# A change to a kernel

A Trainium2 kernel in raw Bass. Each change is traced through the code before it is run; then its result is given, and at the end why.

## The inputs

From the reference program:

~~~python
D_MODEL = 1024
BATCH = 1
SEQ = 256
DEPTH = 1
CHUNK = 64
D_RNN = 1280
H_RNN = 16
RNN_BLOCK = D_RNN // H_RNN
CONV_A = 4
LRU_C = 8.0
H_ATT = 16
HEAD_DIM = 64
D_ATT = H_ATT * HEAD_DIM
Q_BLOCK = 128
D_FF = 3 * D_MODEL
CONV_F = 3
N_BRANCH = 2
D_IN = 2 * D_RNN + 3 * D_ATT + H_ATT + N_BRANCH * D_MODEL
RMS_EPS = 1e-6
DEPTH_2 = 2
N_MIXERS = 2
N_A_LAYERS = (DEPTH_2 + 1) // 2
N_B_LAYERS = DEPTH_2 // 2
HGRN_EXPAND = 128
HGRN_HEADS = D_MODEL // HGRN_EXPAND
HGRN_FDIM = HGRN_HEADS * HGRN_EXPAND
HGRN_IDIM = D_MODEL // HGRN_HEADS
HGRN_CHUNK = 64
ATTN_HEADS = 8
ATTN_HEAD_DIM = D_MODEL // ATTN_HEADS
MOBA_BLOCK = 256
MOBA_TOPK = 3
MOBA_QCHUNK = 32
REL_BUCKETS = 32
REL_MAX_DISTANCE = 1024
D_FF_2 = -(-(8 * D_MODEL) // (3 * 256)) * 256
_drawn_inputs = setup_inputs
def setup_inputs(seed=0):
    out = dict(first_inputs(seed))
    for name, value in second_inputs(seed + 1).items():
        if name != "x":
            out[name + "_2"] = value
    return out
def setup_inputs(seed=0):
    import zlib
    import numpy as np
    out = dict(_drawn_inputs(seed))
    spreads = {}
    factors = {'b_rg_a': 8.0,
     'b_rg_x': 8.0,
     'b_merge': 8.0,
     'conv_f_b': 5.976,
     'norm_mix_2': 6.742,
     'norm_ffn_2': 4.567,
     'hgrn_lb_logits_2': 8.0,
     'hgrn_out_norm_2': 8.0,
     'final_norm_2': 2.832}
    for name, (base, spread) in spreads.items():
        noise = np.random.default_rng([zlib.crc32(name.encode()), seed]).standard_normal(out[name].shape)
        drawn = base * np.exp(spread * noise) if base else spread * noise
        out[name] = __import__('jax').numpy.asarray(drawn.astype(out[name].dtype))
    for name, factor in factors.items():
        out[name] = (out[name] * factor).astype(out[name].dtype)
    return out
~~~

## The kernel

This version passes the check below. Parts that the changes do not touch are left out, as marked.

~~~python
from contextlib import ExitStack
import concourse.bass as bass
from concourse import mybir
F32 = mybir.dt.float32
F32R = mybir.dt.float32r
I32 = mybir.dt.int32
ACT = mybir.ActivationFunctionType
ALU = mybir.AluOpType
AX = mybir.AxisListType
P = 128
S = 256
D = 1024
C = D // P
D_RNN = 1280
R = D_RNN // P
RNN_BLOCK = 80
H_FOX, DH_FOX = 16, 64
H_MOBA, DH_MOBA = 8, 128
BUCKETS = 32
F1 = 3 * D // P
F2 = 2816 // P
# ... lines 22 to 27 stand in the diff
HI_AHEAD, LO_AHEAD = 4, 3
PHASES = [("xa", R, R), ("v", C, C), ("gates", 8, 0), ("ga", R, R), ("qk", 2 * C, 2 * C), ("sa", C, C), ("sb", C, C),
          ("pa", R, C), ("pb", C, C), ("wo", C, C), ("up", 2 * F1, 2 * F1), ("down", F1, C),
          ("hf", C, C), ("hq", C, C), ("hi", C, C), ("hg", C, C), ("ho", C, C),
          ("up1", 2 * F2, 2 * F2), ("down1", 24, C), ("mv", C, C), ("mqk", 2 * C, 2 * C), ("mo", C, C),
          ("up2", 2 * F2, 2 * F2), ("down2", 24, C)]
PART, TILE = {}, {}
_p = _t = 0
for _name, _parts, _tiles in PHASES:
    PART[_name], TILE[_name] = _p, _t
# ... lines 38 to 49 left out
LEVELS = 8
UNITS = 82
def build(nc, stream, par_d, x_d, wf_d, table_d, onehot_d, ident_d, mask_d, lmask_d, out_d):
    scr = nc.dram_tensor("bias_rows", [H_MOBA, P, EXT], F32, kind="Internal")
    row = nc.dram_tensor("bias_row", [H_MOBA, EXT], F32, kind="Internal")
    with ExitStack() as ctx:
        def sb(name, shape, dt=F32):
            return ctx.enter_context(nc.sbuf_tensor(name, shape, dt))
        def sem(name):
            return ctx.enter_context(nc.semaphore(name))
        raw = sb("raw", [P, RING, BLK * P])
        w_hi = sb("w_hi", [P, RING, BLK * P], F32R)
        w_lo = sb("w_lo", [P, RING, BLK * P], F32R)
        h_hi = sb("h_hi", [P, C, S], F32R)
        h_lo = sb("h_lo", [P, C, S], F32R)
        u_hi = sb("u_hi", [P, F1, S], F32R)
# ... lines 66 to 72 stand in the diff
        wf = sb("wf", [P, C * H_FOX])
        att_s = sb("att_s", [P, 2, EXT])
        att_pt = sb("att_pt", [P, 2, EXT])
        stat_s = sb("att_stat", [P, 2, 8])
        ncum = sb("ncum", [H_FOX, S])
        cum_t = sb("cum_t", [P, 2, H_FOX])
        bank = [ctx.enter_context(nc.psum_tensor(f"bank{i}", [P, 512], F32)) for i in range(8)]
        def flat(ap):
            return ap.rearrange("p u t -> p (u t)")
        X = F[:, 52:60, :]
        RSTD = F[:, 81, :]
        SQT, ACC, SQL = F[:, 24, :], F[:, 25, :], F[:, 26, :]
        M = F[:, 12:20, :]
        SQ, HT = F[:, 60:68, :], F[:, 32:40, :]
# ... lines 87 to 92 left out
        WF_HI, WF_LO = (u[:, 2 * R + 2, 0:C * H_FOX] for u in (u_hi, u_lo))
        CUM_TWO, EYE_R = u_hi[:, 2 * R, :], u_hi[:, 2 * R + 1, 0:H_FOX]
        CUM_HI, CUM_LO = u_hi[0:H_FOX, 2 * R, :], u_hi[32:32 + H_FOX, 2 * R, :]
        SGA, SGB = F[:, 44:52, :], F[:, 52:60, :]
        RG, IG, ASQ = F[:, 60:70, :], F[:, 70:80, :], F[:, 48:50, :]
        PRA, PRB = F[:, 70:78, :], F[:, 0:8, :]
        UB, YB, GB, PB, GR = F[:, 0:4, :], F[:, 4:8, :], F[:, 8:10, :], F[:, 10:12, :], F[:, 0:2, :]
        FG, CUM, KK, QS = F[:, 0:8, :], F[:, 8:16, :], F[:, 16:24, :], F[:, 24:32, :]
        INP, OG = F[:, 32:40, :], F[:, 40:48, :]
        LM = flat(F[:, 48:52, :]).bitcast(I32).rearrange("p (l t) -> p l t", l=LEVELS)
        EB = [F[:, 0:8, :], F[:, 60:68, :]]
# ... lines 104 to 110 stand in the diff
            return par[:, COLS[name] + c:COLS[name] + c + 1]
        def dcol(name, e):
            return par[:, bass.ds(e + COLS[name], 1)]
# ... lines 114 to 119 stand in the diff
        x_in = [sem(f"x_half_in{i}") for i in range(2)]
        par_in, wf_in, tab_in, cst_in, x_back, lm_in, bias_in = (
            sem(n) for n in ("par_in", "wf_in", "table_in", "const_in", "x_back", "lmask_in", "bias_in"))
        row_out, ext_out, out_done = sem("bias_row_out"), sem("bias_rows_out"), sem("out_done")
        ones_ready = sem("ones_ready")
        sq_ready, stat_done, rms_ready, rstd_ready = (
            sem(n) for n in ("square_ready", "stat_done", "rms_ready", "rstd_ready"))
        ht_ready, hh_ready, hl_ready, x_ready = sem("h_ready"), sem("h_hi_ready"), sem("h_lo_ready"), sem("x_ready")
        post_t, post_pool = sem("post_scaled"), sem("post_scaled_by_pool")
        ext_mm, ext_ready = sem("bias_rows_made"), sem("bias_rows_ready")
        act_step, dve_step, pool_step = sem("act_step"), sem("dve_step"), sem("pool_step")
        der_ready, sp_ln, lb_exp = sem("derived_ready"), sem("softplus_ln"), sem("lb_exp")
        f_mm, f_ln, cum_ready, cumt_mm, cumt_ready, cum_split, cum_zero, cum_eye, qz_zero = (
            sem(n) for n in ("f_mm", "f_ln", "cum_ready", "cum_t_mm", "cum_t_ready", "cum_split", "cum_zeroed", "head_rows",
                             "queries_zeroed"))
        tap_done, taps_done, xch_ready, xcl_ready = (
            sem(n) for n in ("tap_done", "taps_done", "xc_hi_ready", "xc_lo_ready"))
        gates_evac, ix_done, tanh_done, decay_done, gain_done, root_done, scan_done, ya_done, yah, yal = (
            sem(n) for n in ("gates_evac", "ix_done", "tanh_done", "decay_done", "gain_done", "root_done",
                             "scan_done", "ya_done", "ya_hi_ready", "ya_lo_ready"))
        s_mm, s_evac, mx_done, negmax, exp_done, rsum_done, p_ready, pt_mm, pt_copied, pv_mm, y_hi, y_lo = (
            sem(n) for n in ("scores_mm", "scores_evac", "max_done", "negmax_ready", "exp_done", "rsum_ready",
                             "probs_ready", "probs_t_mm", "probs_t_copied", "pv_mm", "y_hi_ready", "y_lo_ready"))
        merged, mh, ml = sem("merged"), sem("merged_hi"), sem("merged_lo")
        pair_free, gate_ready, uh_ready, ul_ready = (
# ... lines 145 to 161 stand in the diff
        block = ctx.enter_context(nc.Block())
        def lin(i, m, c):
            return c if isinstance(i, int) else i * m + c
        class Chain:
# ... lines 166 to 176 left out
        LAST_BY_ACT = ["post", "post2", "final"]
# ... lines 178 to 185 left out
        def _(sp):
# ... lines 187 to 193 left out
            def load(i, c):
                sp.wait_ge(lo_ready, lin(i, RING, c) - RING + 1)
                src = (stream[bass.ds(lin(i, RING, c), 1), :, :].rearrange("o p f -> p (o f)")
# ... lines 197 to 204 left out
        def _(act):
            A = nc.scalar.activation
            def hi(i, m, c):
                if isinstance(i, int) and c >= PARTS:
                    return
                slot = c % RING
                act.wait_ge(landed[slot], lin(i, 16 * m // RING, 16 * (c // RING + 1)))
                A(w_hi[:, slot, :], raw[:, slot, :], ACT.Copy).then_inc(hi_ready, 1)
            def multiplied(c, i=0, m=0):
                act.wait_ge(part_done, lin(i, m, c + 1))
            def out_of(t):
                return bank[t % BANKS][:, 0:S]
            def rms(norm, columns=False):
                act.wait_ge(stat_done, NORMS[norm] + 1)
                A(RSTD, bank[4][:, 0:S], ACT.Sqrt, scale=1.0 / D, bias=der[:, D_EPS:D_EPS + 1]).then_inc(rms_ready, 1)
                if columns:
                    A(RCOL, bank[4][:, S:S + 2], ACT.Sqrt, scale=1.0 / D,
                      bias=der[:, D_EPS:D_EPS + 1]).then_inc(col_rms, 1)
# ... lines 223 to 242 left out
            for p in range(R // 2):
# ... lines 244 to 246 left out
                for t in pair:
                    act.wait_ge(evacuated, TILE["xa"] + t + 1)
                    A(XC[:, t, :], XA[:, t, :], ACT.Identity, scale=col("conv_w", 3 * R + t),
                      bias=col("conv_b", t)).then_inc(xc_tap, 1)
# ... lines 251 to 281 left out
            def token_pair(name, n, dst, scale):
                multiplied(PART[name] + n + 1)
                for tok in range(2):
                    src = out_of(TILE[name] + n + tok)
                    A(dst[:, 4 * tok + n // 2, :], src, ACT.Copy, scale=scale[:, tok:tok + 1]).then_inc(evacuated, 1)
                for j in range(2):
                    hi(0, 0, PART[name] + n + j + HI_AHEAD)
# ... lines 289 to 340 left out
            def merge_gate(n):
                act.wait_ge(evacuated, TILE["sa"] + n + 1)
                dst = (SGA if n < C else SGB)[:, n % C, :]
# ... lines 344 to 386 left out
            with act.Fori(0, 2 * F1 // 4) as i:
                A(touch, touch, ACT.Gelu_apprx_tanh)
                for p in range(2):
# ... lines 390 to 393 left out
                    for j in (2 * p, 2 * p + 1):
                        A(YB[:, j, :], UB[:, j, :], ACT.Identity, scale=dcol("fconv_w", i * 4 + (2 * 2 * F1 + j)),
                          bias=dcol("fconv_b", i * 4 + j)).then_inc(u_conv, 1)
# ... lines 397 to 400 left out
            for j in range(F1):
                multiplied(PART["down"] + j)
                if j == F1 - 1:
                    A(SQL, out_of(TILE["down"] + j // 3), ACT.Square).then_inc(last_sq, 1)
                if j % 3 == 2:
                    A(M[:, j // 3, :], out_of(TILE["down"] + j // 3), ACT.Copy).then_inc(evacuated, 1)
# ... lines 407 to 413 left out
            rms("n0")
            for t in range(C):
                act.wait_ge(evacuated, TILE["hf"] + t + 1)
                A(FG[:, t, :], FG[:, t, :], ACT.Sigmoid).then_inc(f_raw, 1)
                multiplied(PART["hf"] + t)
                hi(0, 0, PART["hf"] + t + HI_AHEAD)
            for t in range(C):
# ... lines 421 to 461 stand in the diff
                    if j < per * C - 1:
                        hi(0, 0, PART[name] + j + HI_AHEAD)
                    if j % per == per - 1:
                        split(norm, j // per)
                hi(0, 0, PART[name] + per * C - 1 + HI_AHEAD)
            def swiglu(name):
                with act.Fori(0, 2 * F2 // 4) as i:
                    A(touch, touch, ACT.Silu)
                    for j in range(4):
                        multiplied(PART[name] + j, i, 4)
                        if j % 2:
# ... lines 473 to 484 stand in the diff
                split("f0", j)
            hi(0, 0, PART["ho"] + C - 1 + HI_AHEAD)
            rms("f0")
            swiglu("up1")
            feed("down1", 3, "n1")
            rms("n1", columns=True)
            act.wait_ge(col_ready, 3)
# ... lines 492 to 531 left out
        def _(dve):
# ... lines 533 to 541 left out
            def multiplied(c, i=0, m=0):
                dve.wait_ge(part_done, lin(i, m, c + 1))
            def out_of(t):
                return bank[t % BANKS][:, 0:S]
            def step(name, j):
                lo(0, 0, PART[name] + j + LO_AHEAD)
            def columns(n):
                dve.wait_ge(col_mm, n)
                v.tensor_copy(RCOL, bank[4][:, S:S + 2]).then_inc(col_ready, 1)
# ... lines 551 to 557 left out
            def h_low(norm, c):
                dve.wait_ge(hh_ready, H_COUNT[norm] + c + 1)
                v.scalar_tensor_tensor(out=h_lo[:, c, :], in0=X[:, c, :], scalar=col(NEXT[norm], GAIN0[norm] + c),
                                       in1=h_hi[:, c, :].bitcast(F32), op0=ALU.mult,
                                       op1=ALU.subtract).then_inc(hl_ready, 1)
            def normed(dst, t):
                v.tensor_tensor(dst, out_of(t), RSTD, ALU.mult).then_inc(evacuated, 1)
            def add_normed(norm, gain, n0, after):
                rstd(norm)
                def scaled(c):
                    if c % 2 == 0:
                        dve.wait_ge(evacuated, TILE["wo" if norm == "post" else "down"] + c + 1)
                        v.tensor_tensor(M[:, c, :], M[:, c, :], RSTD, ALU.mult).then_inc(post_t, 1)
                scaled(0)
                for c in range(C):
# ... lines 573 to 576 left out
                    else:
                        dve.wait_ge(post_t, (n0 + c) // 2 + 1)
                    v.scalar_tensor_tensor(out=X[:, c, :], in0=M[:, c, :], scalar=col(gain, c), in1=X[:, c, :],
                                           op0=ALU.mult, op1=ALU.add).then_inc(x_ready, 1)
# ... lines 581 to 586 stand in the diff
            for c in range(C):
                h_low("mix", c)
                if c % 4 == 3:
                    lo(0, 0, c // 4)
            l0, l1 = (par[:, COLS["lb"] + C * r:COLS["lb"] + C * r + C] for r in range(2))
            chain.wait(v.tensor_tensor(der[:, D_LB:D_LB + C], l0, l1, ALU.max))
            for r, l in enumerate((l0, l1)):
                v.tensor_tensor(der[:, D_E + C * r:D_E + C * r + C], l, der[:, D_LB:D_LB + C],
                                ALU.subtract).then_inc(der_ready, 1)
# ... lines 596 to 598 left out
            v.tensor_tensor(WF_LO, wf[:, :], WF_HI.bitcast(F32), ALU.subtract).then_inc(wf_split, 1)
# ... lines 600 to 744 left out
            for t in range(C):
                last = (R * t + R - 1) // BLK
# ... lines 747 to 766 left out
            def up_pair(i, p, first=False):
# ... lines 768 to 774 left out
                for j in pair:
                    dve.wait_ge(u_conv, lin(i, 4, j + 1))
                    v.scalar_tensor_tensor(out=YB[:, j, 1:S], in0=UB[:, j, 0:S - 1],
                                           scalar=dcol("fconv_w", lin(i, 4, 2 * F1 + j)), in1=YB[:, j, 1:S],
                                           op0=ALU.mult, op1=ALU.add).then_inc(tap_done, 1)
                for j in pair:
                    dve.wait_ge(tap_done, lin(i, 4, j + 1))
                    v.scalar_tensor_tensor(out=YB[:, j, 2:S], in0=UB[:, j, 0:S - 2],
                                           scalar=dcol("fconv_w", lin(i, 4, j)), in1=YB[:, j, 2:S],
                                           op0=ALU.mult, op1=ALU.add).then_inc(taps_done, 1)
# ... lines 785 to 791 left out
            for j in range(F1):
                step("down", j)
            add_normed("post2", "ffn_post", C, "n0")
            def gate_key(t):
                dve.wait_ge(f_raw, t + 1)
                v.tensor_scalar(FG[:, t, :], FG[:, t, :], der[:, D_1LB + t:D_1LB + t + 1],
# ... lines 798 to 803 stand in the diff
                multiplied(PART["hf"] + t)
                normed(FG[:, t, :], TILE["hf"] + t)
                if t >= 1:
                    step("hf", t)
                    gate_key(t - 1)
            for t in range(C):
                multiplied(PART["hq"] + t)
                normed(QS[:, t, :], TILE["hq"] + t)
# ... lines 812 to 884 stand in the diff
                if t == C - 1:
# ... lines 886 to 891 stand in the diff
                v.tensor_tensor(X[:, t, :], X[:, t, :], M[:, t, :], ALU.add).then_inc(x_ready, 1)
                if t >= 1:
                    h_low("f0", t - 1)
            h_low("f0", C - 1)
            def add_branch(name, per, norm):
                for j in range(per * C):
                    step(name, j)
# ... lines 899 to 901 left out
                    if j % per == per - 1:
                        multiplied(PART[name] + j)
                        v.tensor_tensor(X[:, t, :], X[:, t, :], out_of(TILE[name] + t), ALU.add).then_inc(evacuated, 1)
# ... lines 905 to 966 left out
        def _(pool):
# ... lines 968 to 1024 left out
            def squares(norm, src, count, n0):
                N = C - 1 if norm in LAST_BY_ACT else C
                for c in range(N):
                    pool.wait_ge(count, n0 + c + 1)
                    if c == 0:
                        chain.wait(g.tensor_tensor(ACC, src[:, c, :], src[:, c, :], ALU.mult))
                    else:
                        chain.wait(g.tensor_tensor(SQT, src[:, c, :], src[:, c, :], ALU.mult))
                        ins = g.tensor_tensor(ACC, ACC, SQT, ALU.add)
                        if c < N - 1:
                            chain.wait(ins)
                        else:
                            ins.then_inc(acc_ready, 1)
# ... lines 1038 to 1041 left out
            def products(i, pair, pairs0, tiles_ready, t0):
# ... lines 1043 to 1049 left out
                g.tensor_tensor(dst_l, PB[:, pair:pair + 1, :], dst_h.bitcast(F32), ALU.subtract).then_inc(ul_ready, 1)
# ... lines 1051 to 1054 left out
            squares("post", M, evacuated, TILE["wo"])
            half_scaled("post")
            pair_sums("ffn")
            with pool.Fori(0, F1 // 2) as i:
                for pair in range(2):
                    products(i, pair, 0, taps_done, R)
# ... lines 1061 to 1085 stand in the diff
            for j, (a, e) in enumerate([(0, P), (P, EXT)]):
                pool.dma_start(BIAS[:, :, a:e], bass.AP(tensor=scr, offset=255 - P * j,
                               ap=[[EXT - 1, P], [P * EXT, H_MOBA], [1, e - a]])).then_inc(bias_in, 16)
            squares("n1", X, *X_SRC["n1"])
            squares("f1", X, *X_SRC["f1"])
# ... lines 1091 to 1097 left out
        def _(pe):
            mm = nc.tensor.matmul
# ... lines 1100 to 1104 left out
            def free_bank(i, m, t):
                if t >= BANKS or not isinstance(i, int):
                    pe.wait_ge(evacuated, lin(i, m, t - BANKS + 1))
            def tile(i, c, t, x_hi=h_hi, x_lo=h_lo, low=None, n0=0, blocks=range(BLK)):
                if blocks[0] == 0:
                    pe.wait_ge(lo_ready, lin(i, 4, c + 1))
                    free_bank(i, 4, t)
                for b in blocks:
                    if low is not None:
                        pe.wait_ge(low, n0 + b + 1)
                    last = three(bank[t % BANKS][:, 0:S], c % RING, b, x_hi[:, b, :], x_lo[:, b, :], b == 0,
                                 b == BLK - 1)
                if blocks[-1] == BLK - 1:
                    last.then_inc(part_done, 1)
# ... lines 1119 to 1122 left out
            def stat(norm, columns=False):
                pe.wait_ge(acc_ready, POOL_SUMS.index(norm) + 1)
                last = mm(bank[4][:, 0:S], ones[:, :], ACC, start=True, stop=norm not in LAST_BY_ACT)
                if norm in LAST_BY_ACT:
                    pe.wait_ge(last_sq, LAST_BY_ACT.index(norm) + 1)
                    last = mm(bank[4][:, 0:S], ones[:, :], SQL, start=False, stop=True)
                if columns:
                    for tok in range(2):
                        last = mm(bank[4][:, S + tok:S + tok + 1], ACC[:, tok * P:(tok + 1) * P], ones[:, 0:1],
# ... lines 1132 to 1136 left out
            def pair_stat(norm):
                for n, b in ((3, 3), (4, 5), (5, 7)):
                    pe.wait_ge(pair_sum, 5 * PAIR_SUMS.index(norm) + n)
                    last = mm(bank[4][:, 0:S], ones[:, :], SQ[:, b, :], start=(b == 3), stop=(b == C - 1))
                last.then_inc(stat_done, 1)
            def columns(norm):
                pe.wait_ge(rstd_ready, NORMS[norm] + 1)
                for tok in range(2):
                    last = mm(bank[4][:, S + tok:S + tok + 1], RSTD[0:1, tok * P:(tok + 1) * P], ones[0:1, 0:1],
                              start=True, stop=True)
                last.then_inc(col_mm, 1)
            def after_norm(norm, name, n):
# ... lines 1149 to 1151 left out
                for b in range(BLK):
                    pe.wait_ge(hl_ready, H_COUNT[norm] + b + 1)
                    for j in range(2):
                        last = three(bank[(t + j) % BANKS][:, 0:S], (c + j) % RING, b, h_hi[:, b, :], h_lo[:, b, :],
# ... lines 1156 to 1165 left out
            def token_tile(c, t, n, tok, low=None, n0=0):
                s0 = (c + n) % RING
                if tok == 0:
                    pe.wait_ge(lo_ready, c + n + 2)
                free_bank(0, 0, t + n + tok)
                out = bank[(t + n + tok) % BANKS][:, 0:S].rearrange("p (z f) -> p z f", z=2)
                ts = slice(tok * P, (tok + 1) * P)
                for b in range(BLK):
                    if low is not None:
                        pe.wait_ge(low, n0 + b + 1)
                    f = slice(b * P, (b + 1) * P)
                    mm(out, h_hi[:, b, ts], w_hi[:, s0:s0 + 2, f], start=(b == 0), stop=False)
                    mm(out, h_lo[:, b, ts], w_hi[:, s0:s0 + 2, f], start=False, stop=False)
                    last = mm(out, h_hi[:, b, ts], w_lo[:, s0:s0 + 2, f], start=False, stop=(b == BLK - 1))
                if tok == 1:
                    last.then_inc(part_done, 2)
            def down(name, KT, n0):
                for j in range(24):
# ... lines 1184 to 1187 left out
                    for b in range(min(BLK, KT - BLK * (j % 3))):
# ... lines 1189 to 1191 left out
                        last = three(bank[t % BANKS][:, 0:S], c % RING, b, u_hi[:, k, :], u_lo[:, k, :],
# ... lines 1193 to 1206 left out
            for c in range(C):
# ... lines 1208 to 1210 left out
                last = mm(out, WF_LO[:, ws], h_hi[:, c, :], start=False, stop=(c == C - 1))
# ... lines 1212 to 1217 left out
            for n in range(8):
# ... lines 1219 to 1223 left out
                for j, o in enumerate(GATE_PARTS[n % 2]):
                    out = bank[4 + 2 * (n % 2) + j // 2][:, j % 2 * S:j % 2 * S + S]
                    for k, f in enumerate(GATE_IN[o]):
                        last = three(out, c % RING, b, u_hi[:, 5 * g + f, :], u_lo[:, 5 * g + f, :], k == 0,
# ... lines 1228 to 1232 left out
            for b in range(2):
                last = nc.tensor.transpose(bank[7][:, b * H_FOX:(b + 1) * H_FOX], ncum[:, b * P:(b + 1) * P],
# ... lines 1235 to 1239 left out
            def transposes(n):
# ... lines 1241 to 1244 left out
                for j in range(3):
                    ks = slice(j * P, (j + 1) * P)
                    last = nc.tensor.transpose(bank[6][:, ks], att_s[:, b, ks], ident[:, :])
                last.then_inc(pt_mm, 1)
            def fox_scores(h):
# ... lines 1250 to 1254 left out
                for a, e, qb in ((0, P, 0), (P, EXT, 1)):
                    mm(out[:, a:e], QZ[h % 2][:, t, qb * P:(qb + 1) * P], K[:, t, 0:e - a], start=True, stop=False)
                    last = mm(out[:, a:e], sel, CUM_TWO[:, 0:e - a], start=False, stop=True)
# ... lines 1258 to 1283 left out
            tiles(PART["sb"], TILE["sb"], C)
            for t in range(C):
                for k in range(R):
# ... lines 1287 to 1293 left out
                    last = three(bank[(TILE["pa"] + t) % BANKS][:, 0:S], (PART["pa"] + n) % RING, b, u_hi[:, R + k, :],
                                 u_lo[:, R + k, :], k == 0, k == R - 1)
                    if b == BLK - 1:
                        last.then_inc(part_done, 1)
# ... lines 1298 to 1304 left out
            after_norm("ffn", "up", 2 * F1)
            down("down", F1, 0)
            stat("post2")
            keep_clock(20)
# ... lines 1309 to 1376 stand in the diff
            down("down1", F2, F1)
            for n in range(0, C, 2):
                for tok in range(2):
                    token_tile(PART["mv"], TILE["mv"], n, tok, hl_ready if n + tok == 0 else None, H_COUNT["n1"])
                    if n + tok == 0:
                        stat("n1", columns=True)
            def moba_scores(h):
                out = bank[4 + h % 2]
                pe.wait_ge(evacuated, TILE["mqk"] + 2 * h + 2)
                pe.wait_ge(s_evac, 2 * (H_FOX + h) - 2)
                mm(out[:, 0:P], MQ[:, h, 0:P], MK[:, h, 0:P], start=True, stop=True)
                mm(out[:, P:EXT], MQ[:, h, P:S], MK[:, h, :], start=True, stop=True).then_inc(s_mm, 1)
# ... lines 1389 to 1428 left out
def kernel(**inputs):
# ... lines 1430 to 1464 left out
    hq, hf, hi_, hg = (a["hgrn_w_in_2"][0][:, i * D:(i + 1) * D] for i in range(4))
# ... lines 1466 to 1468 left out
        parts_of(paired(np.concatenate([q, k], axis=1))), parts_of(sa), parts_of(sb_),
# ... lines 1470 to 1473 left out
        parts_of(mv), parts_of(paired(np.concatenate([mq, mk], axis=1))), parts_of(a["moba_w_out_2"][0]),
# ... lines 1475 to 1486 left out
    par = np.ascontiguousarray(par)
    assert par.shape == (P, NCOL)
    x_t = np.ascontiguousarray(a["x"][0].T.reshape(C, P, S).transpose(1, 0, 2))
    wf = np.ascontiguousarray(f.reshape(C, P, H_FOX).transpose(1, 0, 2).reshape(P, C * H_FOX))
    onehot = (np.arange(BUCKETS)[:, None] == bucket_of(255 - np.arange(EXT))[None, :]).astype(np.float32)
    ident = np.eye(P, dtype=np.float32)
# ... lines 1493 to 1500 stand in the diff
    nc = bacc.Bacc("TRN2", target_bir_lowering=False, num_devices=1)
    aps = [nc.dram_tensor("in_" + n, x.shape, mybir.dt.from_np(x.dtype), kind="ExternalInput").ap()
           for n, x in arrays.items()]
    out = nc.dram_tensor("out", (P, C, S), F32, kind="ExternalOutput").ap()
# ... lines 1505 to 1508 left out
~~~

## The check

Each version is built for the chip and then run in the instruction-level simulator with its race detector on. The run must end, and the outputs must be finite and agree with the reference within bounds. A version can fail by a data race, a semaphore race, a deadlock, NaN or inf, wrong values, a read of memory that it has not written, or a refusal by the build. The simulator fills memory that was never written with NaN and refuses most reads of bytes that still belong to an earlier tile.

## Change 1, to the kernel above

~~~diff
--- before.py
+++ after.py
@@ -22,6 +22,7 @@
 EPS = 1e-6
 LRU_C = 8.0
 NEG = -1.0e30
+TINY = 1.0e-18
 BLK = 8
 RING = 4
 BANKS = 4
@@ -66,7 +67,7 @@
         u_lo = sb("u_lo", [P, F1, S], F32R)
         F = sb("work", [P, UNITS, S])
         par = sb("par", [P, NCOL])
-        der = sb("derived", [P, 66])
+        der = sb("derived", [P, 67])
         ident = sb("ident", [P, P])
         mask = sb("mask", [P, EXT])
         ones = sb("ones", [P, P])
@@ -104,7 +105,8 @@
         PD = F[:, 68:76, :].rearrange("p u (z t) -> p (u z) t", z=2)
         PX = F[:, 76:80, :].rearrange("p u (z t) -> p (u z) t", z=2)
         ONES_ROW = F[:, 80, :]
-        OC, OH = F[:, 8:16, :], F[:, 16:24, :]
+        OH = F[:, 16:24, :]
+        CK, LK = KK, OG
         MQ, MK, MV = F[:, 0:8, :], F[:, 8:16, :], F[:, 32:40, :]
         BIAS = flat(F[:, 68:80, :]).rearrange("p (h e) -> p h e", h=H_MOBA)
         def col(name, c=0):
@@ -114,6 +116,7 @@
         D_SP, D_NSP, D_LB, D_1LB, D_T, D_E, D_EPS = 0, 10, 20, 28, 36, 46, 63
         touch = der[:, 62:63]
         RCOL = der[:, 64:66]
+        D_TINY = 66
         landed = [sem(f"part_landed{i}") for i in range(RING)]
         hi_ready, lo_ready = sem("hi_ready"), sem("lo_ready")
         part_done, evacuated = sem("part_done"), sem("evacuated")
@@ -145,17 +148,16 @@
             sem(n) for n in ("pair_free", "gate_ready", "u_hi_ready", "u_lo_ready"))
         f_ready, k_ready, logf_ready, hcum_ready = sem("f_ready"), sem("k_ready"), sem("logf_ready"), sem("hcum_ready")
         pd_zero, one_row = sem("pd_zeroed"), sem("ones_row_ready")
-        arg_ready, dec_ready, x_low, x_up, lev_mm, lev_sel, px_copied = (
-            sem(n) for n in ("level_arg", "level_decay", "level_keys", "level_queries", "level_mm", "level_taken",
-                             "cross_copied"))
-        o_mm, o_evac, o_gated = sem("o_mm"), sem("o_evac"), sem("o_gated")
+        arg_ready, dec_ready, x_up, lev_mm, lev_sel, px_copied = (
+            sem(n) for n in ("level_args", "level_decay", "level_queries", "level_mm", "level_taken", "cross_copied"))
+        logk_ready, ck_ready, pair_keys = sem("log_keys"), sem("keys_in_logs"), sem("neighbour_keys")
+        o_mm, o_sq, o_sum, o_gated = sem("o_mm"), sem("o_squared"), sem("o_squares_added"), sem("o_gated")
         bias_masked = sem("bias_masked")
         acc_ready, col_rms, col_ready = sem("squares_summed"), sem("column_rms"), sem("column_rstd")
         u_conv, f_raw, q_ready, og_ready = sem("conv_tap_ready"), sem("forget_sigmoid"), sem("q_ready"), sem("og_ready")
         oh_hi, oh_lo = sem("o_hi_ready"), sem("o_lo_ready")
         tap_step, col_mm, ga_normed = sem("tap_step"), sem("column_mm"), sem("ga_normed")
-        arg_up, last_sq, pair_sum, xc_tap = (
-            sem(n) for n in ("level_arg_later", "last_square", "squares_paired", "xc_tap_ready"))
+        last_sq, pair_sum, xc_tap = sem("last_square"), sem("squares_paired"), sem("xc_tap_ready")
         wf_split, f_normed, sg_ready, ht_pool, fin_scaled = (
             sem(n) for n in ("wf_split", "f_normed", "merge_gate_ready", "result_by_pool", "result_scaled"))
         square_done, b_done, gelu_done = (sem(n) for n in ("decay_squared", "b_done", "gelu_done"))
@@ -421,41 +423,47 @@
                 if t == 2:
                     act.wait_ge(k_ready, C)
                     A(CUM, FG, ACT.Ln).then_inc(logf_ready, 1)
+                    A(LK, KK, ACT.Ln, bias=der[:, D_TINY:D_TINY + 1]).then_inc(logk_ready, 1)
+                if t == 5:
+                    kodd, eodd = (flat(x).rearrange("p (n b) -> p n b", b=2)[:, :, 1:2] for x in (KK, EB[1]))
+                    A(eodd, kodd, ACT.Copy).then_inc(pair_keys, 1)
                 act.wait_ge(evacuated, TILE["hq"] + t + 1)
                 A(QS[:, t, :], QS[:, t, :], ACT.Silu).then_inc(q_ready, 1)
                 multiplied(PART["hq"] + t)
                 hi(0, 0, PART["hq"] + t + HI_AHEAD)
             A(touch, touch, ACT.Exp)
+            def level_decay(l):
+                act.wait_ge(arg_ready, 2 * (l - 1))
+                A(EB[l % 2], EB[l % 2], ACT.Exp).then_inc(dec_ready, 1)
+            def gate_tile(t):
+                multiplied(PART["hg"] + t)
+                hi(0, 0, PART["hg"] + t + HI_AHEAD)
             act.wait_ge(col_ready, 2)
-            for l in range(1, LEVELS + 1):
-                e, n = EB[l % 2], 2 * (l - 1)
-                act.wait_ge(arg_ready, l)
-                act.wait_ge(arg_up, l)
-                A(e, e, ACT.Exp).then_inc(dec_ready, 1)
-                if l == LEVELS:
-                    act.wait_ge(evacuated, TILE["hg"] + C - 2)
-                    A(OG[:, 0:C - 2, :], OG[:, 0:C - 2, :], ACT.Sigmoid).then_inc(og_ready, 1)
-                if n < C:
-                    token_pair("hi", n, INP, RCOL)
-                else:
-                    for j in range(2):
-                        if l == LEVELS and j == 1:
-                            for g in range(2):
-                                act.wait_ge(lev_mm, 4 + 2 * (LEVELS - 1) + g + 1)
-                                A(PX[:, 4 * g:4 * g + 4, :], bank[4 + g][:, :].rearrange("p (h t) -> p h t", h=4),
-                                  ACT.Copy).then_inc(px_copied, 1)
-                        multiplied(PART["hg"] + n - C + j)
-                        hi(0, 0, PART["hg"] + n - C + j + HI_AHEAD)
+            level_decay(2)
+            for n in range(0, C, 2):
+                token_pair("hi", n, INP, RCOL)
+                level_decay(3 + n // 2)
+            for t in range(0, 4, 2):
+                gate_tile(t)
+                gate_tile(t + 1)
+                level_decay(7 + t // 2)
+            gate_tile(4)
+            gate_tile(5)
+            act.wait_ge(evacuated, TILE["hg"] + C - 2)
+            A(OG[:, 0:C - 2, :], OG[:, 0:C - 2, :], ACT.Sigmoid).then_inc(og_ready, 1)
+            gate_tile(6)
+            for g in range(2):
+                act.wait_ge(lev_mm, 2 * LEVELS + g + 1)
+                A(PX[:, 4 * g:4 * g + 4, :], bank[4 + g][:, :].rearrange("p (h t) -> p h t", h=4),
+                  ACT.Copy).then_inc(px_copied, 1)
+            gate_tile(7)
             act.wait_ge(evacuated, TILE["hg"] + C)
             A(OG[:, C - 2:C, :], OG[:, C - 2:C, :], ACT.Sigmoid).then_inc(og_ready, 1)
+            A(touch, touch, ACT.Sqrt)
             for c in range(C):
-                act.wait_ge(o_mm, c + 1)
-                A(OC[:, c, :], bank[5 + c % 3][:, 0:S], ACT.Copy).then_inc(o_evac, 1)
-                if c >= 1:
-                    act.wait_ge(o_gated, c)
-                    A(u_hi[:, c - 1, :], OH[:, c - 1, :], ACT.Copy).then_inc(oh_hi, 1)
-            act.wait_ge(o_gated, C)
-            A(u_hi[:, C - 1, :], OH[:, C - 1, :], ACT.Copy).then_inc(oh_hi, 1)
+                act.wait_ge(o_gated, c + 1)
+                A(u_hi[:, c, :], OH[:, c, :], ACT.Copy).then_inc(oh_hi, 1)
+                A(SQ[:, c, :], bank[5 + c % 3][:, 0:S], ACT.Square).then_inc(o_sq, 1)
             def feed(name, per, norm):
                 for j in range(per * C):
                     multiplied(PART[name] + j)
@@ -473,12 +481,14 @@
                             act.wait_ge(evacuated, lin(i, 4, TILE[name] + j))
                             A(GB[:, j // 2, :], GR[:, j // 2, :], ACT.Silu).then_inc(gate_ready, 1)
                         hi(i, 4, PART[name] + j + HI_AHEAD)
-            for j in range(2):
+            multiplied(PART["ho"])
+            hi(0, 0, PART["ho"] + HI_AHEAD)
+            rms("o")
+            for j in (1, 2):
                 multiplied(PART["ho"] + j)
                 hi(0, 0, PART["ho"] + j + HI_AHEAD)
-            rms("o")
             for j in range(C):
-                if j >= 2:
+                if j >= 3:
                     multiplied(PART["ho"] + j)
                     if j < C - 1:
                         hi(0, 0, PART["ho"] + j + HI_AHEAD)
@@ -581,6 +591,7 @@
                     if c >= 1:
                         h_low(after, c - 1)
                 h_low(after, C - 1)
+            v.memset(der[:, D_TINY:D_TINY + 1], TINY)
             v.memset(der[:, D_EPS - 1:D_EPS + 1], EPS).then_inc(der_ready, 1)
             v.memset(ones[:, :], 1.0).then_inc(ones_ready, 1)
             dve.wait_ge(par_in, 16)
@@ -798,6 +809,9 @@
                                 der[:, D_LB + t:D_LB + t + 1], ALU.mult, ALU.add).then_inc(f_ready, 1)
                 dve.wait_ge(f_ready, t + 1)
                 v.tensor_scalar(KK[:, t, :], FG[:, t, :], -1.0, 1.0, ALU.mult, ALU.add).then_inc(k_ready, 1)
+            def halves(ap, l):
+                w = flat(ap).rearrange("p (n b) -> p n b", b=2 ** l)
+                return w[:, :, 0:2 ** (l - 1)], w[:, :, 2 ** (l - 1):]
             step("hf", 0)
             rstd("n0")
             for t in range(C):
@@ -812,73 +826,94 @@
                 step("hq", t)
                 if t == 0:
                     gate_key(C - 1)
+                if t == 1:
+                    dve.wait_ge(f_ready, C)
+                    dve.wait_ge(k_ready, C)
+                    v.tensor_tensor(halves(EB[1], 1)[0], halves(KK, 1)[0], halves(FG, 1)[1],
+                                    ALU.mult).then_inc(pair_keys, 1)
                 if t == 2:
                     dve.wait_ge(one_row, 1)
                     dve.wait_ge(logf_ready, 1)
                 for c in {2: [0, 1], 3: [2], 4: [3], 5: [4, 5], 6: [6], 7: [7]}.get(t, []):
                     v.tensor_tensor_scan(CUM[:, c, :], ONES_ROW, CUM[:, c, :], 0.0, ALU.mult,
                                          ALU.add).then_inc(hcum_ready, 1)
-            def halves(ap, l):
-                w = flat(ap).rearrange("p (n b) -> p n b", b=2 ** l)
-                return w[:, :, 0:2 ** (l - 1)], w[:, :, 2 ** (l - 1):]
-            def level_args(l):
-                low, _ = halves(CUM, l)
-                elow, _ = halves(EB[l % 2], l)
+            def level_args(l, later=True, earlier=True):
+                low, up = halves(CUM, l)
+                elow, eup = halves(EB[l % 2], l)
                 n, h = low.shape[1], low.shape[2]
                 mid = low[:, :, h - 1:h].to_broadcast([P, n, h])
                 if l >= 3:
-                    dve.wait_ge(lev_mm, 4 + 2 * (l - 2))
-                v.tensor_tensor(elow, mid, low, ALU.subtract).then_inc(arg_ready, 1)
-            def level_keys(l):
-                klow, _ = halves(KK, l)
-                elow, _ = halves(EB[l % 2], l)
-                dve.wait_ge(dec_ready, l)
-                v.tensor_tensor(elow, elow, klow, ALU.mult).then_inc(x_low, 1)
+                    dve.wait_ge(lev_mm, 2 * (l - 1))
+                if later:
+                    v.tensor_tensor(eup, up, mid, ALU.subtract).then_inc(arg_ready, 1)
+                if earlier:
+                    v.tensor_tensor(elow, mid, halves(CK, l)[0], ALU.subtract).then_inc(arg_ready, 1)
+            def level_queries(l):
+                eup = halves(EB[l % 2], l)[1]
+                dve.wait_ge(dec_ready, l - 1)
+                v.tensor_tensor(eup, eup, halves(QS, l)[1], ALU.mult).then_inc(x_up, 1)
             def take(l):
-                if l == 0:
-                    for g in range(4):
-                        dve.wait_ge(lev_mm, g + 1)
-                        v.copy_predicated(PD[:, 4 * g:4 * g + 4, :], LM[:, 0:1, :].to_broadcast([P, 4, P]),
-                                          bank[4 + g][:, :].rearrange("p (n t) -> p n t", n=4)).then_inc(lev_sel, 1)
-                    return
-                b = 2 ** l
+                b = 2 ** max(l, 1)
+                h = b // 2
+                part = slice(0, h) if l == 0 else slice(h, b)
                 for g in range(2):
-                    dve.wait_ge(lev_sel, 4 if l == 1 else 4 + 2 * (l - 2) + g + 1)
-                    dve.wait_ge(lev_mm, 4 + 2 * (l - 1) + g + 1)
-                    dst = PD[:, 8 * g:8 * g + 8, :].rearrange("p z (n b) -> p z n b", b=b)[:, :, :, b // 2:]
-                    pick = LM[:, l:l + 1, :].rearrange("p l (n b) -> p l n b", b=b)[:, :, :, b // 2:]
-                    src = bank[4 + 2 * (l % 2) + g][:, :].rearrange("p (z n b) -> p z n b", z=8, b=b // 2)
-                    v.copy_predicated(dst, pick.to_broadcast([P, 8, P // b, b // 2]), src).then_inc(lev_sel, 1)
+                    if l >= 1:
+                        dve.wait_ge(lev_sel, 2 * (l - 1) + g + 1)
+                    dve.wait_ge(lev_mm, 2 * l + g + 1)
+                    dst = PD[:, 8 * g:8 * g + 8, :].rearrange("p z (n b) -> p z n b", b=b)[:, :, :, part]
+                    pick = LM[:, l:l + 1, :].rearrange("p l (n b) -> p l n b", b=b)[:, :, :, part]
+                    src = bank[4 + 2 * (l % 2) + g][:, :].rearrange("p (z n b) -> p z n b", z=8, b=h)
+                    v.copy_predicated(dst, pick.to_broadcast([P, 8, P // b, h]), src).then_inc(lev_sel, 1)
+            def gate_evict(t):
+                multiplied(PART["hg"] + t)
+                normed(OG[:, t, :], TILE["hg"] + t)
+            columns(2)
             dve.wait_ge(hcum_ready, C)
+            dve.wait_ge(pair_keys, 2)
+            level_args(2, earlier=False)
+            step("hi", 0)
             dve.wait_ge(lm_in, 16)
             dve.wait_ge(pd_zero, 1)
-            level_args(1)
-            columns(2)
-            for l in range(1, LEVELS + 1):
-                n = 2 * (l - 1)
+            take(0)
+            dve.wait_ge(logk_ready, 1)
+            v.tensor_tensor(CK, CUM, LK, ALU.subtract).then_inc(ck_ready, 1)
+            dve.wait_ge(ck_ready, 1)
+            level_args(2, later=False)
+            level_queries(2)
+            step("hi", 1)
+            for l in range(3, LEVELS + 1):
+                level_args(l)
+                take(l - 2)
+                n = 2 * (l - 2)
                 step("hi", n)
-                if l < LEVELS:
-                    level_args(l + 1)
-                level_keys(l)
-                take(l - 1)
+                level_queries(l)
+                if l >= 7:
+                    dve.wait_ge(evacuated, TILE["hg"])
+                    gate_evict(2 * (l - 7))
+                    gate_evict(2 * (l - 7) + 1)
                 step("hi", n + 1)
-                if n == C:
-                    dve.wait_ge(evacuated, TILE["hg"])
-                for t in (n - C, n - C + 1):
-                    if t >= 0:
-                        multiplied(PART["hg"] + t)
-                        normed(OG[:, t, :], TILE["hg"] + t)
-            for c in range(C + 1):
-                if c < C:
-                    dve.wait_ge(og_ready, 1 if c < C - 2 else 2)
-                    dve.wait_ge(o_evac, c + 1)
-                    v.scalar_tensor_tensor(out=OH[:, c, :], in0=OC[:, c, :], scalar=col("out_norm", c), in1=OG[:, c, :],
-                                           op0=ALU.mult, op1=ALU.mult).then_inc(o_gated, 1)
-                if c >= 1:
-                    dve.wait_ge(oh_hi, c)
-                    v.tensor_tensor(u_lo[:, c - 1, :], OH[:, c - 1, :], u_hi[:, c - 1, :].bitcast(F32),
-                                    ALU.subtract).then_inc(oh_lo, 1)
-            for t in range(3):
+            gate_evict(4)
+            gate_evict(5)
+            take(LEVELS - 1)
+            step("hg", 6)
+            gate_evict(6)
+            step("hg", 7)
+            gate_evict(7)
+            def gated(c):
+                dve.wait_ge(og_ready, 1 if c < C - 2 else 2)
+                dve.wait_ge(o_mm, c + 1)
+                v.scalar_tensor_tensor(out=OH[:, c, :], in0=bank[5 + c % 3][:, 0:S], scalar=col("out_norm", c),
+                                       in1=OG[:, c, :], op0=ALU.mult, op1=ALU.mult).then_inc(o_gated, 1)
+            def head_lo(c):
+                dve.wait_ge(oh_hi, c + 1)
+                v.tensor_tensor(u_lo[:, c, :], OH[:, c, :], u_hi[:, c, :].bitcast(F32),
+                                ALU.subtract).then_inc(oh_lo, 1)
+            gated(0)
+            for c in range(1, C):
+                gated(c)
+                head_lo(c - 1)
+            head_lo(C - 1)
+            for t in range(2):
                 step("ho", t)
             rstd("o")
             for t in range(C):
@@ -886,6 +921,8 @@
                     step("ho", t)
                 multiplied(PART["ho"] + t)
                 normed(M[:, t, :], TILE["ho"] + t)
+                if t == 0:
+                    step("ho", 2)
                 if 3 <= t < C - 1:
                     step("ho", t)
                 dve.wait_ge(evacuated, TILE["ho"] + t + 1)
@@ -1061,25 +1098,12 @@
             squares("post2", M, evacuated, TILE["down"])
             half_scaled("post2")
             pair_sums("n0")
-            def halves(ap, l):
-                w = flat(ap).rearrange("p (n b) -> p n b", b=2 ** l)
-                return w[:, :, 0:2 ** (l - 1)], w[:, :, 2 ** (l - 1):]
-            def level_args(l):
-                low, up = halves(CUM, l)
-                n, h = low.shape[1], low.shape[2]
-                if l >= 3:
-                    pool.wait_ge(lev_mm, 4 + 2 * (l - 2))
-                g.tensor_tensor(halves(EB[l % 2], l)[1], up, low[:, :, h - 1:h].to_broadcast([P, n, h]),
-                                ALU.subtract).then_inc(arg_up, 1)
-            pool.wait_ge(hcum_ready, C)
-            level_args(1)
-            for l in range(1, LEVELS + 1):
-                if l < LEVELS:
-                    level_args(l + 1)
-                w, q = halves(EB[l % 2], l)[1], halves(QS, l)[1]
-                pool.wait_ge(dec_ready, l)
-                g.tensor_tensor(w, w, q, ALU.mult).then_inc(x_up, 1)
-            squares("o", OC, o_evac, 0)
+            pool.wait_ge(o_sq, 2)
+            g.tensor_tensor(ACC, SQ[:, 0, :], SQ[:, 1, :], ALU.add).then_inc(o_sum, 1)
+            for c in range(2, C):
+                pool.wait_ge(o_sq, c + 1)
+                pool.wait_ge(o_sum, c - 1)
+                g.tensor_tensor(ACC, ACC, SQ[:, c, :], ALU.add).then_inc(acc_ready if c == C - 1 else o_sum, 1)
             squares("f0", X, *X_SRC["f0"])
             swiglu("up1", F1)
             pool.wait_ge(ext_out, 16)
@@ -1309,68 +1333,75 @@
             after_norm("n0", "hf", 2 * C)
             columns("n0")
             def level_mm(l):
+                b = 2 ** max(l, 1)
+                h = b // 2
+                keys, queries = (KK if l == 0 else EB[l % 2]), (QS if l < 2 else EB[l % 2])
+                part = slice(0, h) if l == 0 else slice(h, b)
+                if l >= 2:
+                    pe.wait_ge(x_up, l - 1)
                 for g in range(2):
-                    if l <= 2:
-                        pe.wait_ge(lev_sel, 3 + g if l == 1 else 4)
-                    else:
-                        pe.wait_ge(lev_sel, 4 + 2 * (l - 3) + g + 1)
+                    if l >= 2:
+                        pe.wait_ge(lev_sel, 2 * (l - 2) + g + 1)
                     for j in range(8):
                         c, tok = (8 * g + j) // 2, slice(j % 2 * P, (j % 2 + 1) * P)
                         out = bank[4 + 2 * (l % 2) + g][:, j * P // 2:(j + 1) * P // 2]
-                        later = EB[l % 2][:, c, tok].rearrange("p (n b) -> p n b", b=2 ** l)[:, :, 2 ** (l - 1):]
-                        last = mm(out.rearrange("p (n b) -> p n b", b=2 ** (l - 1)), EB[l % 2][:, c, tok], later,
-                                  start=True, stop=True)
-                    last.then_inc(lev_mm, 1)
-            def diagonal_mm():
-                for g in range(4):
-                    for j in range(4):
-                        c, tok = (4 * g + j) // 2, slice(j % 2 * P, (j % 2 + 1) * P)
-                        last = mm(bank[4 + g][:, j * P:(j + 1) * P], KK[:, c, tok], QS[:, c, tok], start=True,
+                        later = queries[:, c, tok].rearrange("p (n b) -> p n b", b=b)[:, :, part]
+                        last = mm(out.rearrange("p (n b) -> p n b", b=h), keys[:, c, tok], later, start=True,
                                   stop=True)
                     last.then_inc(lev_mm, 1)
             def across_mm():
+                pe.wait_ge(x_up, LEVELS - 1)
                 for g in range(2):
-                    pe.wait_ge(lev_sel, 4 + 2 * (LEVELS - 3) + g + 1)
+                    pe.wait_ge(lev_sel, 2 * (LEVELS - 2) + g + 1)
                     for j in range(4):
                         c = 4 * g + j
                         last = mm(bank[4 + g][:, j * P:(j + 1) * P], EB[0][:, c, 0:P], EB[0][:, c, P:S], start=True,
                                   stop=True)
                     last.then_inc(lev_mm, 1)
-            for l in range(1, LEVELS + 1):
+            def hi_tile(n, tok):
+                token_tile(PART["hi"], TILE["hi"], n, tok)
+            def hg_tile(t):
+                tile(0, PART["hg"] + t, TILE["hg"] + t)
+            hi_tile(0, 0)
+            pe.wait_ge(k_ready, C)
+            pe.wait_ge(q_ready, C)
+            pe.wait_ge(col_ready, 2)
+            level_mm(0)
+            hi_tile(0, 1)
+            pe.wait_ge(pair_keys, 2)
+            level_mm(1)
+            for l in range(2, LEVELS):
                 n = 2 * (l - 1)
-                if n < C:
-                    token_tile(PART["hi"], TILE["hi"], n, 0)
-                    if l == 1:
-                        pe.wait_ge(k_ready, C)
-                        pe.wait_ge(q_ready, C)
-                        pe.wait_ge(col_ready, 2)
-                        diagonal_mm()
-                    token_tile(PART["hi"], TILE["hi"], n, 1)
-                else:
-                    for t in (n - C, n - C + 1)[:2 if l < LEVELS else 1]:
-                        tile(0, PART["hg"] + t, TILE["hg"] + t)
-                pe.wait_ge(x_low, l)
-                pe.wait_ge(x_up, l)
-                if l < LEVELS:
-                    level_mm(l)
-                else:
-                    across_mm()
-            tile(0, PART["hg"] + C - 1, TILE["hg"] + C - 1)
-            pe.wait_ge(lev_sel, 4 + 2 * (LEVELS - 1))
-            pe.wait_ge(px_copied, 2)
-            for c in range(C):
+                for j in range(2):
+                    if n < C:
+                        hi_tile(n, j)
+                    else:
+                        hg_tile(n - C + j)
+                level_mm(l)
+            hg_tile(6)
+            across_mm()
+            hg_tile(7)
+            def head(c):
                 out = bank[5 + c % 3]
                 if c >= 3:
-                    pe.wait_ge(o_evac, c - 2)
+                    pe.wait_ge(o_sq, c - 2)
                 def it(tok):
                     return flat(INP[:, 4 * tok:4 * tok + 4, :])[:, c * P:(c + 1) * P]
                 mm(out[:, 0:P], it(0), PD[:, 2 * c, :], start=True, stop=True)
                 mm(out[:, P:S], it(0), PX[:, c, :], start=True, stop=False)
                 mm(out[:, P:S], it(1), PD[:, 2 * c + 1, :], start=False, stop=True).then_inc(o_mm, 1)
-            tile(0, PART["ho"], TILE["ho"], u_hi, u_lo, low=oh_lo)
-            for t in (1, 2):
-                tile(0, PART["ho"] + t, TILE["ho"] + t, u_hi, u_lo)
+            def out_blocks(b):
+                for t in range(3):
+                    tile(0, PART["ho"] + t, TILE["ho"] + t, u_hi, u_lo, oh_lo, 0, range(b, b + 1))
+            pe.wait_ge(lev_sel, 2 * LEVELS)
+            pe.wait_ge(px_copied, 2)
+            for c in range(C):
+                head(c)
+                if c >= 2:
+                    out_blocks(c - 2)
+            out_blocks(C - 2)
             stat("o")
+            out_blocks(C - 1)
             for t in range(3, C):
                 tile(0, PART["ho"] + t, TILE["ho"] + t, u_hi, u_lo)
             after_norm("f0", "up1", 2 * F2)
@@ -1493,8 +1524,9 @@
     causal = np.where(np.arange(P)[None, :] <= np.arange(P)[:, None], 0.0, NEG).astype(np.float32)
     mask = np.concatenate([causal, np.zeros((P, P), np.float32), causal], axis=1)
     s, t = np.arange(P)[:, None], np.arange(P)[None, :]
-    lmask = np.stack([s == t] + [(s >> l == t >> l) & (s >> (l - 1) != t >> (l - 1)) & (s < t)
-                                 for l in range(1, LEVELS)], axis=1).astype(np.int32)
+    lmask = np.stack([s == t, (s >> 1 == t >> 1) & (s <= t)]
+                     + [(s >> l == t >> l) & (s >> (l - 1) != t >> (l - 1)) & (s < t)
+                        for l in range(2, LEVELS)], axis=1).astype(np.int32)
     arrays = {"stream": stream, "par": par, "x_t": x_t, "wf": wf,
               "table": np.ascontiguousarray(a["rel_bias_table_2"]), "onehot": onehot, "ident": ident,
               "mask": mask, "lmask": np.ascontiguousarray(lmask)}
~~~

### Trace

**1. Hunks in order.**
- `TINY`; `der` grows to `[P, 67]`, `D_TINY = 66`.
- `OC` goes; `CK, LK = KK, OG` alias F[16:24] and F[40:48]; `OH` stays F[16:24].
- Semaphores: `x_low, o_evac, arg_up` go; `logk_ready, ck_ready, pair_keys, o_sq, o_sum` come.
- ACT: `Ln` into LK, copy into the odd columns of EB[1], new level order, `Square` from banks 5..7 into SQ, `rms("o")` moved earlier.
- DVE: `memset` of TINY, even columns of EB[1], both level arguments, `take` recounted, `gated` reads PSUM, `step("ho", 2)` moved.
- Pool: level work removed, sum of SQ into ACC.
- PE: `level_mm(0..7)`, `head` interleaved with `out_blocks`.
- Host: `lmask[1]` includes the diagonal.

**2. TINY.** The memset has no increment; the next DVE memset increments `der_ready`. The Trainium skill (PSUM page) gives the DVE queue as strict FIFO, and ACT's read comes after `k_ready` = 8, far later on that queue. Column 66 is written before `Ln` reads it.

**3. EB[1] = F[60:68] = SQ, new early writes.** DVE writes at hq t=1, ACT at t=5. The earlier reader is PE's stat for "n0", which precedes `rms("n0")` on ACT and `rstd("n0")` on DVE. The writes touch even and odd columns, disjoint bytes. PE reads after `pair_keys` ≥ 2, the total of both engines, so only one set of increments meets it. LK writes F[40:48] after `k_ready` = 8; its earlier users are left out.

**4. `level_args(2, earlier=False)` writes EB[0] = FG.** The last readers of FG: `Ln` (DVE waited `logf_ready`) and DVE's own product (`pair_keys` ≥ 2 waited just before). Both are ordered.

**5. `CK = CUM - LK` overwrites KK.** Are all readers done? PE `level_mm(0)` increments `lev_mm` to 1, 2; `take(0)` waits both. ACT's copy is covered by `pair_keys` = 2, ACT's `Ln` by `logk_ready`. `level_mm(1)` reads EB[1] and QS, not KK. The `ck_ready` wait guards the next read. No reader is left open.

**6. Counts.** `arg_ready`: level 2 gives 2, level l gives 2(l−1); `level_decay(l)` waits that; level 8 gives 14. `dec_ready` after level l is l−1, as `level_queries` waits; `x_up` likewise, `across_mm` waits 7. `lev_mm` after level l is 2(l+1): `level_args(3)` waits 4, the end of `level_mm(1)`, last reader of EB[1]; `level_args(8)` waits 14, the end of level 6. `across_mm` gives 17, 18; ACT waits 2·8+g+1 = 17, 18. `lev_sel` after `take(l)` is 2(l+1); `level_mm(l)` waits 2(l−2)+g+1, the take of l−2 in the same bank; `across_mm` waits 13, 14 = `take(6)`; the heads wait 16. QS read by DVE: `take(0)` waited PE, which waited `q_ready` = 8. Bank 4's column read by `columns(2)` is closed by `col_ready` ≥ 2 before `level_mm(0)`.

**7. Values.** Level 0, b=2, part 0: keys KK, even queries, mask s==t on even t. Level 1: odd t; even key k_s·f_{s+1}, odd key k_t on the diagonal, matching the new mask. Higher levels: exp(mid − cum + ln k) = k·exp(mid − cum). `Ln(k + 1e-18)` stays finite if k = 1 − f ≥ 0; f = sigmoid·(1−lb)+lb could round just above 1 only at a saturated sigmoid, a small NaN risk given `norm_mix_2` ×6.7.

**8. Ring progress in hi/hg.** PE `hi_tile(n,0)` needs lo of parts n, n+1; `step("hi", j)` splits part j+3 and needs hi of j+3, issued by ACT after `token_pair` for part j−1. DVE trip l=3: args(3), take(1), step 2 (part 5; hi issued in `token_pair(0)`), queries(3) needs decay 3, after `token_pair(0)`; step 3 (part 6) needs `token_pair(2)`, which needs PE tiles n=2, issued after `level_mm(1)`. PE then `level_mm(2)`, tiles n=4 need parts 4, 5: done. Trip l=7: args(7) needs level 5, which follows hg 0, 1; hg tile 0 waits `evacuated` for hi tile 4. DVE evicts hg 0, 1 in trip 7; PE needs those for hg 4, 5, after `level_mm(6)`: met. Trip 8: step 12 (part 15, hi after hg 3), queries(8), evict 2, 3, step 13 (ho part 0, hi after hg 4). PE hg 6 needs evict 2 and part 14. Nothing circles.

**9. `evacuated` from two engines, OG = LK.** `dve.wait_ge(evacuated, TILE["hg"])` precedes DVE's first increment, so ACT's come first. LK's reader, the CK subtraction, is earlier on DVE with `ck_ready` waited. Ordered.

**10. Heads.** `gated(c)` reads bank 5+c%3 after `o_mm`; ACT squares the same bank only after `o_gated` ≥ c+1, so the two PSUM reads never overlap. PE `head(3)` rewrites bank 5 after `o_sq` ≥ 1, which follows `o_gated` ≥ 1. Bank 5's PX copy is closed by `px_copied` = 2. OH overwrites CK: its last reader `level_args(8)` is on DVE, and `gated(0)` waits `og_ready`, which ACT issues after waiting `arg_ready` = 14. SQ overwrites EB[1]: last reader `level_mm(7)` precedes `o_mm` on PE. One PSUM input in `scalar_tensor_tensor` is legal.

**11. `out_blocks` and the ring.** `out_blocks(0)` runs three tiles with `blocks[0] == 0`, waiting lo of ho parts 0, 1, 2 and banks of hg tiles 4, 5, 6. `step("hi", 13)`, `step("hg", 6)`, `step("hg", 7)` give ho 0, 1, 2; their hi come in `gate_tile(4..6)`. Slots: hg 7 plus ho 0..2 fill the ring of 4. Three groups are open in three different banks. `low` waits `oh_lo` ≥ b+1; `head_lo(b)` follows `gated(b+1)`, and `head(b+2)` precedes on PE. Met.

**12. The tail.** PE order: `out_blocks(6)`, `stat("o")`, `out_blocks(7)` (which increments `part_done` for ho 0, 1, 2), tile 3. `stat("o")` needs `acc_ready`: pool needs `o_sq` = 8, from ACT after `o_gated` = 8; no `part_done` is needed. Bank 4 was freed by `px_copied`. DVE `step("ho", 0)` splits ho 3: hi came in `gate_tile(7)`. `step("ho", 1)` needs hi of ho 4, issued after `multiplied(PART["ho"])`. Then ACT `rms("o")`, DVE `rstd("o")`, `normed` tile 0, `step("ho", 2)` needs hi of ho 5, which ACT issues after `rms` for j=1. PE tile 3 reuses a bank four tiles back (hg 7); tile 4 needs ho 0 evacuated. DVE t=3 steps part 6 (hi at j=2), t=4 part 7 (j=3). The body of `lo` is left out. No cycle appears.

**13. Pool sum.** c=2 waits `o_sum` 1; c=7 waits 6, produced by the first add plus c=2..6. ACC's earlier reader `stat("post2")` lies behind the `o_sq` chain. One `acc_ready` increment, as before.

**14. Weighing.** No certain fault was found. The riskiest new access is the in-place `CK` write over KK, closed by `take(0)`'s `lev_mm` waits, `pair_keys` = 2 and `logk_ready`. Remaining risks, in order: NaN or inaccuracy from `Ln` of a tiny or negative k, then an unordered earlier user of F[40:48]. The forecast is a pass.

Verdict before the run: it passes the check (chance of passing: 66 in 100).

### Result

The version passed the check.

## Why change 1 passed

A near version failed with a data race:

~~~text
PsumBankConflict: PSUM bank conflict (core 0): Activation READ(bank5) and the earlier DVE READ(bank5) both use PSUM bank 5, partitions 0-31, and nothing orders them: the earlier instruction is DVE instruction #792 and engine Activation is only synchronized with DVE instructions through #791.
[cut]
~~~

From that version to this one:

~~~diff
--- before.py
+++ after.py
@@ -461,13 +461,8 @@
             A(OG[:, C - 2:C, :], OG[:, C - 2:C, :], ACT.Sigmoid).then_inc(og_ready, 1)
             A(touch, touch, ACT.Sqrt)
-            def head_hi(c):
+            for c in range(C):
                 act.wait_ge(o_gated, c + 1)
                 A(u_hi[:, c, :], OH[:, c, :], ACT.Copy).then_inc(oh_hi, 1)
-            for c in range(C):
-                act.wait_ge(o_mm, c + 1)
                 A(SQ[:, c, :], bank[5 + c % 3][:, 0:S], ACT.Square).then_inc(o_sq, 1)
-                if c >= 1:
-                    head_hi(c - 1)
-            head_hi(C - 1)
             def feed(name, per, norm):
                 for j in range(per * C):
@@ -1391,5 +1386,4 @@
                 if c >= 3:
                     pe.wait_ge(o_sq, c - 2)
-                    pe.wait_ge(o_gated, c - 2)
                 def it(tok):
                     return flat(INP[:, 4 * tok:4 * tok + 4, :])[:, c * P:(c + 1) * P]
~~~

The place most open to failure is the head loop, where two engines read one PSUM bank. DVE's `gated(c)` reads `bank[5 + c % 3][:, 0:S]`, and ACT's `Square` reads the same region into `SQ`. The Trainium skill, page "PSUM — Partial Sum Buffer", states that two engines on one bank and quadrant at once collide, a read against a read included.

In this version ACT's loop opens with `act.wait_ge(o_gated, c + 1)`. `o_gated` is raised by the DVE instruction that reads the bank, so the `Square` of head c starts after that read has completed.

In the near version the `Square` stood behind `act.wait_ge(o_mm, c + 1)` only, and the `o_gated` wait came later, in `head_hi(c - 1)`. At c = 0 both engines were released by `o_mm` ≥ 1 on bank 5. The message names an Activation read and an earlier DVE read of bank 5, with ACT synchronized only through #791, one short of #792. The pair is `gated(0)` and the first `Square`: ACT had waited `evacuated` ≥ `TILE["hg"] + C`, raised by `gate_evict(7)`, which is the last DVE instruction before `gated(0)`. Message and skill page agree.

The dropped `pe.wait_ge(o_gated, c - 2)` is implied here: `head(3)` waits `o_sq` ≥ 1, which follows `o_gated` ≥ 1. A run on the chip: not run.

The trace in hindsight. The forecast was right. Step 10 decided it: the `Square` follows `o_gated` ≥ c+1, and `head(3)` waits `o_sq` ≥ 1. Step 14 ranked the `CK` write over `KK` as riskiest, while the near version broke at the bank 5 reads of step 10. The pass settles, for these inputs in the simulator, the `Ln` doubt of step 7 and the F[40:48] doubt of step 3. Steps 3, 8, 11 and 12 rested on left-out lines: the earlier users of F[40:48] and the body of `lo`. Step 2 took DVE's queue order together with ACT's wait for `k_ready` = 8 as completion of the `TINY` memset; no printed line shows an ACT wait on `der_ready`, and the memset needs none. Step 13 names only `stat("post2")` as the earlier reader of `ACC`, though `ACC` is `F[:, 25, :]`, a unit of `QS`; the `o_sq` chain orders the readers of `QS` as well.

To carry over. When an evacuation copy is removed and two engines read a matmul's PSUM bank directly, check that one reader waits on the other reader's completion semaphore. A shared wait on the matmul leaves the two reads unordered.
